# A change to a kernel

A Trainium2 kernel in raw Bass. Each change is traced through the code before it is run; then its result is given, and at the end why.

## The inputs

From the reference program:

~~~python
D_MODEL = 1024
BATCH = 1
SEQ = 512
DEPTH = 2
CHUNK = 64
HEAD_DIM = 64
ROT_DIM = HEAD_DIM // 4
ROPE_THETA = 500000.0
N_HEADS_A = 6
N_HEADS_B = 5
N_HEADS_C = 5
WIDTH_A = N_HEADS_A * HEAD_DIM
WIDTH_B = N_HEADS_B * HEAD_DIM
WIDTH_C = N_HEADS_C * HEAD_DIM
MIX_WIDTH = WIDTH_A + WIDTH_B + WIDTH_C
IDX_HEADS = 8
IDX_DIM = 64
TOPK_MAX = 256
PREV_CHUNKS = 8
BAND = (PREV_CHUNKS + 1) * CHUNK
REL_CLIP = 128
Q_BLOCK = 128
N_BRANCH = 3
FFN_HIDDEN = -(-8 * D_MODEL // (3 * 256)) * 256
RMS_EPS = 1e-6
FORGET_BIAS_LO = 2.0
FORGET_BIAS_HI = 6.0
SPLIT_SIZES = (WIDTH_A, WIDTH_A, WIDTH_A, IDX_HEADS * IDX_DIM, IDX_DIM, IDX_HEADS,
               3 * WIDTH_B, 3 * WIDTH_C, N_HEADS_C, N_BRANCH * D_MODEL)
IN_WIDTH = sum(SPLIT_SIZES)
CTX_LEN = 256
GRID_W = 64
POOL_WIDTH = 512
POOL_WINDOWS = (2, 4, 8, 16)
POOL_GROUPS = len(POOL_WINDOWS)
POOL_GC = POOL_WIDTH // POOL_GROUPS
N_HEADS = 4
V_DIM = 2 * HEAD_DIM
QK_WIDTH = N_HEADS * 2 * HEAD_DIM
ROPE_BASE = 10000.0
def setup_inputs(seed=0):
    out = dict(first_inputs(seed))
    for name, value in second_inputs(seed + 1).items():
        if name != "x":
            out[name + "_2"] = value
    return out
def setup_inputs(seed=0):
    import zlib
    import numpy as np
    out = dict(_drawn_inputs(seed))
    spreads = {}
    factors = {'ada_b': 3.679,
     'norm1_g': 4.099,
     'rel_bias': 3.373,
     'g_mix_2': 7.047,
     'g_mlp_2': 3.836,
     'lam_q2_2': 5.216,
     'g_subln_2': 8.0}
    for name, (base, spread) in spreads.items():
        noise = np.random.default_rng([zlib.crc32(name.encode()), seed]).standard_normal(out[name].shape)
        drawn = base * np.exp(spread * noise) if base else spread * noise
        out[name] = __import__('jax').numpy.asarray(drawn.astype(out[name].dtype))
    for name, factor in factors.items():
        out[name] = (out[name] * factor).astype(out[name].dtype)
    return out
~~~

## The kernel

This version passes the check below. Parts that the changes do not touch are left out, as marked.

~~~python
from contextlib import ExitStack
import numpy as np
import concourse.bass as bass
from concourse import mybir
from concourse.alu_op_type import AluOpType as ALU
F32 = mybir.dt.float32
F32R = mybir.dt.float32r
BF16 = mybir.dt.bfloat16
I32 = mybir.dt.int32
ACT = mybir.ActivationFunctionType
AX = mybir.AxisListType
P = 128
# ... lines 13 to 36 left out
TILE_OF = {("A", "q"): 0, ("A", "k"): 3, ("A", "v"): 6, ("B", "q"): 14, ("B", "k"): 16, ("B", "v"): 18,
# ... lines 38 to 46 left out
DEPTH = 2
# ... lines 48 to 54 left out
HEADS = {"A": HA, "B": HB, "C": HC}
HEAD_ORDER = {"A": tuple(range(HA)), "B": tuple(range(HB)), "C": (4, 0, 1, 2, 3)}
LAST_VALUES = {"A": ("A", 2), "B": ("B", 1), "C": ("C", 2)}
# ... lines 58 to 71 left out
    def at(self, *key):
        return self.sem, self.counts.get(key, self.step)
class Map:
    def __init__(self, nc, at):
        self.nc, self.at = nc, at
    def take(self, name, shape, dt=F32):
        size = int(np.prod(shape[1:])) * (2 if dt == BF16 else 4)
        t = self.nc.alloc_sbuf_tensor_at(name, shape, dt, offset=self.at)
        self.at += -(-size // 32) * 32
        return t
def ada_groups():
    def slots(layer, j0, j1):
        return [(layer + j // 24, j % 24) for j in range(j0, j1)]
    g = {"start": slots(0, 0, 8)}
    for l in range(DEPTH):
        g["norm1", l] = slots(l, 8, 10 if l else 8)
        g["rope", l] = slots(l, 10 if l else 8, 14)
        g["A", l] = slots(l, 14, 22)
        g["B", l] = slots(l, 22, 30)
# ... lines 91 to 105 stand in the diff
          2: (("p", 2), ("q", 3), ("k", 3), ("u", 1)), 3: (("u", 0), ("end", 0))}
FILL = {"index": [("A", "q", c) for c in range(3)],
        "top": [("A", which, c) for which in "vk" for c in range(3)] + [("B", "v", 0), ("B", "v", 1), ("B", "q", 0)],
        "A": [("B", "q", 1), ("B", "k", 0), ("B", "k", 1)],
        "B": ([("C", "v", c) for c in range(3)] + [("C", "q", 2), ("C", "k", 2), ("C", "q", 0), ("C", "q", 1), ("C", "k", 0),
                                                  ("C", "fcol", 0), ("C", "k", 1)]),
        "C": [("gate", "", g) for g in range(6)]}
FILL_BANKS = {"index": (7, 5, 6), "top": (0, 1, 2, 3), "A": (4, 5), "B": (4, 5), "C": (4, 5)}
FORGET_AT = {("v", 2): "absolute", ("q", 2): "log", ("k", 2): "sum", ("k", 1): "columns"}
ROPE_ORDER = (0, 3, 1, 4, 2, 5)
STEPS2 = {"q": KT, "k": KT + 4, "u": KT, "p": 1, "v": 3 * KT, "end": 16}
SPLIT2_AT = {0: 4, 1: 5, 2: 3, 3: 2, 6: 6, 7: 1, 10: 0}
OUT2_AT = {3: 4, 4: 5, 7: 3, 8: 2, 9: 6, 11: 1, 13: 0}
CENTRE_IN = {("q", 2): 3, ("v", 1): 2, ("u", 0): 1}
PART2 = {"u": 0, "q": 1, "k": 2}
OUT2_ORDER = (4, 5, 6, 3, 2, 1, 0, 7)
# ... lines 122 to 138 left out
def out_tile(kind, h):
    return 5 if h == 4 and kind != "A" else {"A": 0, "B": 3, "C": 6}[kind] + h // 2
def tile_kind(kind, t):
    return "C" if (kind, t) == ("B", 2) else kind
def pace(steps, total, slots):
    done = 0
    for i in range(slots):
        for _ in range(done, (i + 1) * total // slots):
            next(steps)
        done = (i + 1) * total // slots
        if i == slots - 1:
            for _ in steps:
# ... lines 151 to 154 left out
def slab_order(a):
    order = []
    def ada_slot(layer, j):
        order.append((("ada", layer, j), KT, 256,
                      [(slice(0, KT), slice(0, 256), P, rows_of(a["ada_w"][layer], 0, KT, j * 256, 256))]))
    def ada(group):
        for layer, j in ADA[group]:
            ada_slot(layer, j)
    def matrix(key, w, c0, cols, kt=KT, r0=0):
        order.append((key, kt, cols, [(slice(0, kt), slice(0, cols), P, rows_of(w, r0, kt, c0, cols))]))
    ada("start")
    for l in range(DEPTH):
# ... lines 167 to 169 left out
        def ada_some(group, j0, j1):
            for slot in ADA[group, l][j0:j1]:
                ada_slot(*slot)
        matrix((l, "qi", 0), wi, TQI * P, 256)
        matrix((l, "ki"), wi, TKI * P, P)
        ada(("norm1", l))
        matrix((l, "qi", 1), wi, TQI * P + 256, 256)
        part("A", "q", 0)
        part("A", "q", 1)
        part("A", "v", 0)
        part("A", "v", 1)
        ada_some("rope", 0, 1)
        part("A", "k", 0)
        ada_some("rope", 1, 3)
        part("A", "k", 1)
        ada_some("rope", 3, 4)
        part("B", "v", 0)
        ada_some("rope", 4, 6)
        part("B", "q", 0)
        part("B", "k", 0)
        ada_some("A", 0, 8)
        part("C", "v", 0)
        part("C", "v", 1)
        ada_some("B", 0, 2)
        part("C", "q", 1)
        part("C", "k", 1)
        ada_some("B", 2, 4)
        part("C", "q", 0)
        ada_some("B", 4, 6)
        part("C", "k", 0)
        ada_some("B", 6, 8)
# ... lines 201 to 210 left out
        for t0, nt in CHUNKS1:
            for t in range(t0, t0 + nt):
                order.append(((l, "ffn", t), KT, 256,
                              [(slice(0, KT), slice(0, P), P, rows_of(a["w_ffn_in"][l], 0, KT, t * P, P)),
                               (slice(0, KT), slice(P, 2 * P), P, rows_of(a["w_ffn_in"][l], 0, KT, t * P + FFN, P))]))
                if t == 1:
                    ada(("norm2", l))
                if l == DEPTH - 1 and 2 <= t < 2 + len(ADA["feed", l]):
                    ada_slot(*ADA["feed", l][t - 2])
            for i in range(4):
                matrix((l, "down", t0, i), a["w_ffn_out"][l], i * 256, 256, kt=nt, r0=t0 * P)
    for L in range(DEPTH):
        w = a["w_in_2"][L]
        def qk_slab(n):
            order.append(((L, "qk", n), KT, 256,
                          [(slice(0, KT), slice(0, P), P, rows_of(w, 0, KT, POOLW + n * P, P)),
# ... lines 227 to 232 stand in the diff
        matrix((L, "v2", 1), w, 3 * POOLW + 256, 256)
        qk_slab(3)
        matrix((L, "u", 0), w, 0, 256)
        for i in range(4):
            matrix((L, "out2", i), a["w_out_2"][L], i * 256, 256)
        for chunk in range(DFF // D):
            for i in range(5):
# ... lines 240 to 247 stand in the diff
                        ada_slot(*slot)
            for i in range(4):
                matrix((L, "down2", chunk, i), a["w_mlp2_2"][L], i * 256, 256, r0=chunk * D)
    return order
def program(nc, counts, a):
    tensor, vector, scalar, gpsimd, sync = nc.tensor, nc.vector, nc.scalar, nc.gpsimd, nc.sync
    scope = ExitStack()
    def signal(name, step=1):
        return Signal(nc, scope, name, counts, step)
    top = Map(nc, SBUF0)
    X = top.take("x", [P, KT, TA])
    raw = top.take("raw_weights", [P, RAW, SLOT])
    whi = top.take("weights_hi", [P, 2, SLOT], F32R)
    wlo = top.take("weights_lo", [P, 2, SLOT], F32R)
    cst = top.take("constants", [P, 6, P])
# ... lines 263 to 266 left out
    ada_bias = top.take("ada_bias", [P, 2 * DEPTH, 48])
# ... lines 268 to 346 left out
    psum = scope.enter_context(nc.psum_tensor("psum", [P, 8 * 512], F32))
    bank = [psum[:, 512 * n:512 * n + 512] for n in range(8)]
# ... lines 349 to 355 left out
    for n, (key, kt, cols, pieces) in enumerate(order):
        slab[key] = (n % RAW, n_split % 2, kt, cols)
        n_split += key[0] != "ada"
    arrived = [signal(f"weights_arrived{r}", 16) for r in range(RAW)]
    loaded = {n: signal(f"loaded_{n}", 16) for n in
              ("cond", "const", "causal", "ada_bias", "pos", "rope", "x", "ctx", "negsel", "cols", "diagonals", "g1",
# ... lines 362 to 365 left out
    ada_row, ada_col = signal("ada_row_done"), signal("ada_columns_done")
# ... lines 367 to 369 left out
    ada_moved, probs, probt_out, biased = (signal(n) for n in ("ada_row_out", "probabilities", "prob_t_out", "bias_made"))
    o_hi, hid_hi, act_misc = signal("o_rounded"), signal("hidden_rounded"), signal("act_aside")
    paired, inverted, scaled, h_lo = (signal(n) for n in ("squares_paired", "inverted", "scaled", "h_split"))
    mod_done, roped, indexed, found = (signal(n) for n in ("mod_done", "roped", "indexed", "found"))
# ... lines 374 to 379 left out
        at = 0 if work.shape[-1] == TA else TC
        return work[:, n, x0 - at:x1 - at]
    def queries(kind, t):
        return q_b[:, t, :] if kind == "B" and t < 2 else qk[:, t, :]
    def keys(kind, t):
        return k_b[:, t, :] if kind == "B" and t < 2 else qk[:, 3 + t, :]
    def values_of(kind, c):
        if kind == "B" and c < 2:
            return X[:, :, c * P:c * P + P].rearrange("p (n a) d -> p n a d", a=2)[:, :, 0, :]
        return val[:, :, c * P:c * P + P]
    def staged(kind, c):
        return staging_c[:, c % 2, :] if kind == "C" else soft[:, 3 + (c + 3 * (kind == "B")) % 2, :]
# ... lines 392 to 399 left out
    def sync_engine():
        for n, (key, kt, cols, pieces) in enumerate(order):
            r = n % RAW
            view = raw[:, r, 0:kt * cols].rearrange("p (k n) -> p k n", k=kt)
            if n >= RAW and order[n - RAW][0][0] == "ada":
# ... lines 405 to 415 left out
    def gpsimd_engine():
        used = [None, None]
        for n, (key, kt, cols, pieces) in enumerate(order):
            if key[0] == "ada":
# ... lines 420 to 432 left out
    def tensor_engine():
        free = [dve_misc.at("init")] * 8
        tensor.wait_ge(*loaded["const"].at())
        tensor.wait_ge(*loaded["negsel"].at())
        def ada_steps(name, l=None):
            rounds = ada_rounds(ADA[name if l is None else (name, l)])
            bk, cols = ADA_BANKS[name]
            if not rounds:
                return
            def columns(r):
                layer, j = rounds[r][-1]
                tensor.wait_ge(*ada_moved.at(layer, j))
                if r == 0:
                    tensor.wait_ge(*free[cols])
                for h in range(2):
                    at = 3 * ROUND * (2 * r + h)
                    ins = tensor.matmul(bank[cols][:, at:at + 3 * ROUND], ada_rows[:, r % 2, h * P:h * P + P],
                                        sel[:, 0:3 * ROUND], start=r == 0 and h == 0,
                                        stop=r == len(rounds) - 1 and h == 1, skip_group_check=True)
                ins.then_inc(*ada_col.up(layer, j))
                for slot in rounds[r]:
                    ada_col.note(*slot)
            for rnd, slots in enumerate(rounds):
                for c, (layer, j) in enumerate(slots):
                    r = slab["ada", layer, j][0]
                    view = raw[:, r, 0:KT * 256].rearrange("p (k n) -> p k n", k=KT)
                    tensor.wait_ge(*arrived[r].at("ada", layer, j))
                    if c == 0:
                        tensor.wait_ge(*free[bk])
                    at = 3 * (ROUND - 1 - c)
                    for kk in range(2):
                        for g in range(4):
                            ins = tensor.matmul(bank[bk][32 * g:32 * g + 32, 0:256], cond[:, 4 * kk + g, at:at + 32],
                                                view[:, 4 * kk + g, :], start=c == 0 and kk == 0,
                                                stop=c == len(slots) - 1 and kk == 1, tile_position=(0, 32 * g))
                    ins.then_inc(*ada_row.up("ada", layer, j))
                    if c == 0 and rnd:
                        columns(rnd - 1)
                    yield
                free[bk] = ada_moved.at(*slots[-1])
            columns(len(rounds) - 1)
            yield
            free[cols] = mod_done.at(name, l)
        def finish(steps):
            for _ in steps:
                pass
        def product(out, stationary, moving, first, last, shared=False):
            (sh, sl), (mh, ml) = stationary, moving
            tensor.matmul(out, sh, mh, start=first, stop=False, skip_group_check=shared)
            tensor.matmul(out, sh, ml, start=False, stop=False, skip_group_check=shared)
            return tensor.matmul(out, sl, mh, start=False, stop=last, skip_group_check=shared)
        def split_slab(key):
            _, r, kt, cols = slab[key]
            tensor.wait_ge(*split.at(*key, 0))
            second_half[kt // 2] = split.at(*key, 1)
            return tuple(w[:, r, 0:kt * cols].rearrange("p (k n) -> p k n", k=kt) for w in (whi, wlo))
        pending, second_half = {}, {}
        def linear(key, w, c, h, cuts, banks, rows=None, k0=0):
# ... lines 491 to 504 left out
        def wide(keys, w, h, cuts, banks):
# ... lines 506 to 508 left out
            for k in range(KT):
# ... lines 510 to 513 left out
                places = iter(banks)
# ... lines 515 to 535 left out
            ins.then_inc(*meaned.up(which, l))
            free[6] = rooted.at(which, l)
        def spread_root(which, l, s, columns, n, ready):
            tensor.wait_ge(*ready)
            tensor.wait_ge(*free[7 - s])
            for j in range(n // P):
                ins = tensor.matmul(bank[7 - s][:, j * P:j * P + P], columns[:, j:j + 1].to_broadcast((P, P)), ident,
                                    start=True, stop=True)
            ins.then_inc(*spread.up(which, l, s))
        def spread_roots(segs, which, l):
            for s, (x0, x1, h0, m) in enumerate(segs):
                spread_root(which, l, s, roots[s], x1 - x0, inverted.at(which, l))
                free[7 - s] = scaled.at(which, l, s, KT - 1)
        def norm_parts(segs, which, l):
            for k in range(KT):
                pending[k] = [h_lo.at(which, l, s, k) for s in range(len(segs))]
# ... lines 552 to 558 stand in the diff
                spread_roots(segs, which, l)
                next(steps, None)
            held["modulation"] = steps
            if which != "final":
                norm_parts(segs, which, l)
        def enter(segs):
            out = [bank[7][:, 0:4], bank[7][:, 4:8]]
            spread_root("in1", 0, 1, roots[1], TC, inverted.at("ctx1", 0))
            free[6] = scaled.at("in1", 0, 1, KT - 1)
            tensor.wait_ge(*free[7])
            tensor.wait_ge(*paired.at("final1", None, 0, KT - 2))
            tile_sums(out[0], work1, 0, TC, TA, True, False)
            tensor.wait_ge(*paired.at("in1", 0, 0, KT - 2))
            tile_sums(out[1], work2, 0, TC, TA, False, False)
            tensor.wait_ge(*squared.at("final1", None, 0, KT - 1))
            tile_sums(out[0], work1, 1, TC, TA, False, False)
# ... lines 575 to 584 left out
        late, held = [], {}
        def tile1(l, kind, which, c, bk):
# ... lines 587 to 590 left out
            if first:
                held["slab"] = split_slab(slab_key)
            hi, lo = held["slab"]
# ... lines 594 to 631 left out
        def index(l):
# ... lines 633 to 638 left out
            finish(held["modulation"])
# ... lines 640 to 683 left out
        def top(l):
            steps = ada_steps("rope", l)
            turns = iter(ROPE_ORDER)
            for n, (kind, which, c, bk) in enumerate(fill_banks("top")):
                for k, _ in enumerate(tile1(l, kind, which, c, bk)):
                    if (kind, which, c) in (("B", "v", 1), ("B", "q", 0)) and k in (0, 3, 6):
                        t = next(turns)
                        swap(qk[:, t, :], T, 4 + t // 3, (l, "A", t), perm, moved.at(l, "A", "qk"[t // 3], t % 3))
                if n >= 2:
                    next(steps, None)
            finish(steps)
        def attend(l, kind):
            heads = HEADS[kind]
            units = [(h, i) for h in HEAD_ORDER[kind] for i in range(TT)]
            def scores(u):
                h, i = units[u]
                w, bk = (i + 1) * P, u % 2
                if i == 0:
                    tensor.wait_ge(*padded.at(l, kind, h))
                    tensor.wait_ge(*(roped.at(l, "A", 3 + h // 2) if kind == "A" else
# ... lines 704 to 713 left out
                if kind == "A":
# ... lines 715 to 718 left out
                elif kind == "B":
# ... lines 720 to 734 left out
            def values(u):
                (h, i), q = units[u], u % 2
                tensor.wait_ge(*probt_out.at(l, kind, u))
                if i == 0:
                    tensor.wait_ge(*free[3])
                    if (kind, h) == ("B", 4):
# ... lines 741 to 747 left out
            steps = ada_steps(kind, l) if kind != "C" else iter(())
            fill = pace(fill1(l, kind), fill_steps(kind), len(units) + 2)
            scores(0)
            for u in range(len(units) + 2):
# ... lines 752 to 761 left out
                if u % 5 in (1, 3):
                    next(steps, None)
            finish(steps)
# ... lines 765 to 803 left out
        def feed(l):
            trickle = ada_steps("feed", l) if l == DEPTH - 1 else iter(())
            for t0, nt in CHUNKS1:
                for t in range(t0, t0 + nt):
                    q = t % 2
                    w = split_slab((l, "ffn", t))
                    if t == 0:
                        wide([(l, "ffn", 0, 0), (l, "ffn", 0, 1)], w, (hh, hl), [[(0, T)]] * 2, [0, 1])
                        finish(held["modulation"])
# ... lines 813 to 819 left out
                if l == DEPTH - 1 and t0 == CHUNKS1[-1][0]:
# ... lines 821 to 823 left out
        def first_layer(l):
            norm([(TC, TA, 0, 0)], work1, "norm1", l)
# ... lines 826 to 831 left out
            norm([(TC, TA, 0, 0)], work_out, "norm2", l)
            feed(l)
        def attend2(L, last, segs, value_tile, swap2):
            units = units2(last)
            per = len(units) // NH2
            ring, held = 0, {}
# ... lines 838 to 919 left out
            def out_part(i, k):
                if k == OUT2_ORDER[0]:
                    held["out2", i] = split_slab((L, "out2", i))
# ... lines 923 to 926 left out
                hi, lo = held["out2", i]
# ... lines 928 to 941 left out
            def extra(n):
                nonlocal ring
                late = []
                for kind, m in TILES2[n]:
# ... lines 946 to 966 left out
                    else:
                        part = PART2[kind]
                        slab_key, c = ((L, "u", m // 2), m % 2) if kind == "u" else ((L, "qk", m), part - 1)
                        if kind == "q" or (kind, m % 2) == ("u", 1):
                            held[slab_key] = split_slab(slab_key)
                        hi, lo = held[slab_key]
# ... lines 973 to 1013 left out
        def second_layer(L):
            last = L == DEPTH - 1
# ... lines 1016 to 1022 left out
                                  (hi[:, k, :], lo[:, k, :]), k == 0, k == KT - 1)
                    if k == KT - 1:
                        ins.then_inc(*tile.up(L, "v2", half, n))
                        free[bk] = moved.at(L, "v2", half, n)
                    if k % 2:
                        yield
            def swap2(part, n, bk):
                swap((q_t, k_t)[part - 1][:, n, TC:TA], T, bk, (L, "2", part, n), perm2,
                     moved.at(L, "in2", part, n, "tok"))
                free[bk] = roped.at(L, "2", part, n)
            both = [(TC, TA, TC, 1), (0, TC, 0, 2)]
            if L:
                norm(both, work2, "in1", L)
            else:
                enter(both)
            segs = [TOK] if last else [CTX, TOK]
# ... lines 1039 to 1044 stand in the diff
            tensor.wait_ge(*loaded["axial"].at())
            free[0] = free[1] = moved.at(L, "in2", 1, 0)
            free[2] = free[3] = moved.at(L, "in2", 2, 0)
            w = split_slab((L, "v2", 0))
            for n in range(TA // P):
                for _ in value_tile(0, n, w, 4 + n % 2):
                    pass
                if n in (1, 3):
                    swap2(1 + n // 2, 0, 1 if n == 1 else 3)
            tile.note("slab", L, "v2", 0)
            attend2(L, last, segs, value_tile, swap2)
            outs = [(TC, TA, 1, TC)] if last else [(TC, TA, 1, TC), (0, TC, 2, 0)]
            residual(("out2",), L, (gh, gl), outs, {}, 2)
            norm([(TC, TA, TC, 1)] if last else [(TC, TA, TC, 1), (0, TC, 0, 2)], work2, "in2", L)
            for chunk in range(DFF // D):
                if chunk == 0:
                    trickle = ada_steps("gm", L)
                elif chunk == 1 and not last:
                    trickle = ada_steps("up2", L)
                for i in range(4):
                    w = split_slab((L, "up2", chunk, i))
# ... lines 1066 to 1071 stand in the diff
                        if (chunk, i) != (0, 0):
                            linear((L, "up2", chunk, n), w, c * P, (gh, gl), segs, banks)
                        if chunk or n >= 2:
                            next(trickle, None)
                        for s, bk in enumerate(banks):
                            free[bk] = hid_lo.at(L, "2", chunk, n, s)
                    tile.note("slab", L, "up2", chunk, i)
                if chunk in (0, DFF // D - 1):
                    finish(trickle)
                residual(("down2", chunk), L, (uh2, ul2), outs,
                         {n: [hid_lo.at(L, "2", chunk, n)] for n in range(KT)})
        tensor.wait_ge(*dve_misc.at("cond"))
        start = ada_steps("start")
        for _ in range(ROUND - 1):
            next(start)
        sums([(TC, TA, 0, 0)], work1, "norm1", 0)
        next(start)
        spread_roots([(TC, TA, 0, 0)], "norm1", 0)
        finish(start)
        for l in range(DEPTH):
            first_layer(l)
        for L in range(DEPTH):
# ... lines 1094 to 1102 left out
    def scalar_engine():
# ... lines 1104 to 1112 left out
        scalar.dma_start(small[:, 0, 0:2], a["rope_cols"]).then_inc(*loaded["rope"].up())
# ... lines 1114 to 1116 left out
        def ada_steps(name, l=None):
            bk, cols = ADA_BANKS[name]
            for r, slots in enumerate(ada_rounds(ADA[name if l is None else (name, l)])):
                for _ in slots:
                    yield
                scalar.wait_ge(*ada_row.at("ada", *slots[-1]))
                scalar.copy(ada_rows[:, r % 2, :], bank[bk][:, 0:256]).then_inc(*ada_moved.up(*slots[-1]))
                for slot in slots:
                    ada_moved.note(*slot)
            yield
        def finish(steps):
            for _ in steps:
                pass
# ... lines 1130 to 1136 left out
                                  ACT.Square, scale=scale).then_inc(*squared.up(which, l, s, k))
        def root(segs, which, l):
            n = sum(x1 - x0 for x0, x1, h0, m in segs) // P
            scalar.wait_ge(*meaned.at(which, l))
            scalar.activation(small[:, 9:11, :].rearrange("p a c -> p (a c)")[:, 0:n], bank[6][:, 256:256 + n], ACT.Sqrt,
                              bias=eps[:, 0:1]).then_inc(*rooted.up(which, l))
        def enter_root():
            scalar.wait_ge(*meaned.at("in1", 0))
            scalar.activation(root1, bank[7][:, 0:4], ACT.Sqrt, bias=eps[:, 0:1]).then_inc(*rooted.up("final1"))
            scalar.wait_ge(*dve_misc.at("mean2"))
            scalar.activation(root2, root2, ACT.Sqrt, bias=eps[:, 0:1]).then_inc(*rooted.up("in1", 0))
        def norm(segs, which, l, hi):
            if (which, l) == ("in1", 0):
                enter_root()
            elif (which, l) != ("norm1", 0):
# ... lines 1152 to 1158 stand in the diff
                    scalar.activation(hi[:, k, h0:h0 + x1 - x0], bank[4 + n % 2][:, 0:x1 - x0], ACT.Identity,
                                      bias=col[:, 1, k, m:m + 1]).then_inc(*h_hi.up(which, l, s, k))
                    n += 1
        def index(l):
            qi = [val[:].rearrange("p n c -> p (n c)")[:, T * n:T * n + T] for n in range(3)] + [frow[:, 0, :]]
            relu, ki = soft[:, 3:5, :], soft[:, 5, :]
            def move_query(n, bk):
                scalar.wait_ge(*tile.at(l, "qi", n))
                scalar.activation(qi[n], bank[bk][:, :], ACT.Identity,
                                  bias=bt[:, TQI + n:TQI + n + 1]).then_inc(*moved.up(l, "qi", n))
            scalar.wait_ge(*h_lo.at("norm1", l, 0, KT - 1))
            move_query(0, 0)
            move_query(1, 1)
            scalar.wait_ge(*tile.at(l, "ki"))
            scalar.activation(ki, bank[2][:, :], ACT.Identity, bias=bt[:, TKI:TKI + 1]).then_inc(*moved.up(l, "ki"))
            scalar.activation(z, bank[2][heads_c, :], ACT.Identity, bias=bt[heads_c, TKI:TKI + 1]).then_inc(*moved.up(l, "f"))
# ... lines 1175 to 1191 left out
        def move_tile1(l, kind, which, c, bk):
# ... lines 1193 to 1204 left out
            else:
                if (kind, c) == ("A", 0):
                    scalar.wait_ge(*indexed.at(l, HI * (TT - 1) - 1))
                elif kind == "B" and c < 2:
                    scalar.wait_ge(*turned.at(l, "A", "v", c + 1))
# ... lines 1210 to 1234 left out
        def top(l):
            steps = ada_steps("rope", l)
            fill = fill1(l, "top")
            for n in range(len(FILL["top"])):
                for k in range(KT):
                    next(fill)
                if n >= 2:
                    next(steps, None)
            finish(steps)
        def attend(l, kind):
            heads = HEADS[kind]
            units = [(h, i) for h in HEAD_ORDER[kind] for i in range(TT)]
            def bias(u):
                (h, i), q = units[u], u % 2
                w = (i + 1) * P
                if i == 0:
                    scalar.wait_ge(*aside.at(l, "nf", h))
                    if u == 0:
                        scalar.wait_ge(*dve_misc.at(l, "fcol"))
                        scalar.wait_ge(*maxed.at(l, "B", HB * TT - 1))
# ... lines 1255 to 1258 left out
            def exponential(u):
                w, q, bk = (units[u][1] + 1) * P, u % 2, u % 2
                nm, rs = stat[:, u % 4, 0:1], stat[:, u % 4, 1:2]
                src, scale = bank[bk][:, 0:w], 1.0 if kind == "A" else -1.0
# ... lines 1263 to 1279 left out
            def pad(n):
# ... lines 1281 to 1283 left out
                if kind == "A":
                    scalar.wait_ge(*zeroed.at(l))
                    scalar.wait_ge(*roped.at(l, "A", h // 2))
# ... lines 1287 to 1290 left out
                elif kind != "A":
# ... lines 1292 to 1295 left out
            steps = ada_steps(kind, l) if kind != "C" else iter(())
            fill = pace(fill1(l, kind), fill_steps(kind), len(units) + 2)
            pad(0)
            if kind == "A":
# ... lines 1300 to 1302 left out
            for u in range(len(units) + 2):
                if u + 1 < len(units):
                    if kind == "B" and units[u + 1][1] == 1 and units[u + 1][0] + 1 < heads:
# ... lines 1306 to 1317 left out
                if u % 5 in (1, 3):
                    next(steps, None)
            finish(steps)
# ... lines 1321 to 1344 left out
        def feed(l):
            trickle = ada_steps("feed", l) if l == DEPTH - 1 else iter(())
            for t0, nt in CHUNKS1:
                for t in range(t0, t0 + nt):
# ... lines 1349 to 1354 left out
                    else:
                        scalar.wait_ge(*h_lo.at("norm2", l, 0, KT - 1))
# ... lines 1357 to 1361 left out
                if l == DEPTH - 1 and t0 == CHUNKS1[1][0]:
# ... lines 1363 to 1366 left out
        def first_layer(l):
            seg = [(TC, TA, 0, 0)]
            norm(seg, "norm1", l, hh)
# ... lines 1370 to 1375 left out
            for n in range(KT):
                square(n, seg, work_out, "norm2", l, [summed.at(l, "out", n, 0)])
            norm(seg, "norm2", l, hh)
            if l < DEPTH - 1:
                scalar.wait_ge(*dve_misc.at("scales", "norm2", l, 0))
# ... lines 1381 to 1384 left out
            feed(l)
            if l == DEPTH - 1:
                scalar.wait_ge(*meaned.at("ctx1", 0))
                scalar.activation(roots[1], bank[6][:, 256:258], ACT.Sqrt, bias=eps[:, 0:1]).then_inc(*rooted.up("ctx1", 0))
            for n in range(KT):
                key = ("norm1", l + 1) if l < DEPTH - 1 else ("final1", None)
                square(n, seg, work1, *key, [summed.at(l, "down", CHUNKS1[-1][0], n, 0)])
                if l == DEPTH - 1:
                    square(n, seg, work2, "in1", 0, [summed.at(l, "down", CHUNKS1[-1][0], n, 0)])
        def layer_columns2(L):
            scalar.dma_start(pcol2[:], a["cols2"][L]).then_inc(*loaded["cols2"].up(L, 0))
            scalar.dma_start(lamr, a["lam"][L:L + 1].to_broadcast((P, 4, HD))).then_inc(*loaded["cols2"].up(L))
        def lambdas(L):
            scalar.wait_ge(*dve_misc.at(L, "lam"))
            scalar.activation(lams[:, 2:4], lams[:, 0:2], ACT.Exp).then_inc(*act_misc.up(L, "lam"))
        def second_layer(L):
            last = L == DEPTH - 1
            segs = [TOK] if last else [CTX, TOK]
# ... lines 1403 to 1411 stand in the diff
                for (c0, c1), (bk, at) in zip([CTX, TOK] if part == 2 else segs, places):
                    src = bank[bk][:, at:at + c1 - c0]
                    if part == 0:
                        o = PAD if c0 == 0 else 3 * PAD
                        ins = scalar.copy(u_t[:, n, o + c0:o + c1], src)
                    else:
                        ins = scalar.activation((q_t, k_t)[part - 1][:, n, c0:c1], src, ACT.Copy,
                                                scale=HD ** -0.5 if part == 1 else 1.0)
                ins.then_inc(*moved.up(L, "in2", part, n))
                moved.note(L, "in2", part, n, "tok")
            def move_segment(part, n, c0, c1, bk):
                seg, src = "tok" if c0 else "ctx", bank[bk][:, 0:c1 - c0]
                scalar.wait_ge(*tile.at(L, "in2", part, n, seg))
                if part == 0:
                    o = PAD if c0 == 0 else 3 * PAD
# ... lines 1427 to 1450 left out
            for chunk in range(DFF // D):
                if chunk == 0:
                    trickle = ada_steps("gm", L)
                elif chunk == 1 and not last:
                    trickle = ada_steps("up2", L)
                for n in range(KT):
                    if chunk or n >= 2:
                        next(trickle, None)
                    for s, (c0, c1) in enumerate(segs):
                        bk = n % 4 if last else 2 * (n % 3) + s
                        scalar.wait_ge(*tile.at(L, "up2", chunk, n))
                        if count >= 2:
                            scalar.wait_ge(*dve_misc.at(L, "square", count - 2))
                        scalar.activation(sq2[:, count % 2, 0:c1 - c0], bank[bk][:, 0:c1 - c0],
                                          ACT.Relu).then_inc(*moved.up(L, "relu2", chunk, n, s))
                        count += 1
                    for s, (c0, c1) in enumerate(segs):
                        bk = n % 4 if last else 2 * (n % 3) + s
                        scalar.wait_ge(*dve_misc.at(L, "square", count - len(segs) + s))
                        if chunk and not n and not s:
                            scalar.wait_ge(*tile.at(L, "down2", chunk - 1, KT - 1))
                        scalar.copy(uh2[:, n, c0:c1], bank[bk][:, 0:c1 - c0]).then_inc(*hid_hi.up(L, "2", chunk, n, s))
                if chunk in (0, DFF // D - 1):
                    finish(trickle)
# ... lines 1475 to 1609 left out
        for n in range(KT):
            square(n, [(TC, TA, 0, 0)], work1, "norm1", 0, [loaded["x"].at()])
        root([(TC, TA, 0, 0)], "norm1", 0)
        finish(ada_steps("start"))
        scalar.dma_start(gf1[:], a["final1_cols"]).then_inc(*loaded["g1"].up())
        for l in range(DEPTH):
# ... lines 1616 to 1619 left out
        for L in range(DEPTH):
            second_layer(L)
        root([(TC, TA, TC, 1)], "final", None)
    def vector_engine():
# ... lines 1624 to 1636 left out
        def ada_finish(name, l=None):
            rounds = ada_rounds(ADA[name if l is None else (name, l)])
            cols = ADA_BANKS[name][1]
            vector.wait_ge(*ada_col.at(*rounds[-1][-1]))
            for r, slots in enumerate(rounds):
                at, n = 0, len(slots)
                found_columns = bank[cols][:, 6 * ROUND * r:6 * ROUND * r + 6 * ROUND].rearrange(
                    "p (h c m) -> p c h m", h=2, m=3)
                while at < n:
                    (layer, j0), end = slots[at], at + 1
                    while end < n and slots[end] == (layer, j0 + end - at):
                        end += 1
                    j1 = j0 + end - at
                    for m in range(3):
                        ins = vector.tensor_tensor(
                            mod[:, 2 * j0:2 * j1, m].rearrange("p (c h) -> p c h", h=2), found_columns[:, at:end, :, m],
                            ada_bias[:, layer, 2 * j0:2 * j1].rearrange("p (c h) -> p c h", h=2), ALU.add)
                    ins.then_inc(*mod_done.up(name, l))
                    at = end
# ... lines 1656 to 1690 left out
        def norm(segs, which, l, hi, lo):
            if (which, l) == ("in1", 0):
                enter()
            elif (which, l) != ("norm1", 0):
                invert(segs, which, l)
            steps = [(k, s) for k in range(KT) for s in range(len(segs))]
            def scale(n):
                k, s = steps[n]
# ... lines 1699 to 1701 left out
                if n >= 2:
                    vector.wait_ge(*h_lo.at(which, l, steps[n - 2][1], steps[n - 2][0]))
# ... lines 1704 to 1706 left out
            def low(n):
                k, s = steps[n]
# ... lines 1709 to 1714 left out
            for n in range(len(steps) + 1):
                if n < len(steps):
# ... lines 1717 to 1719 left out
        def angles():
            vector.wait_ge(*loaded["rope"].at())
# ... lines 1722 to 1748 left out
        def rope(x, bk, key, ready):
# ... lines 1750 to 1766 left out
        def index(l):
# ... lines 1768 to 1771 left out
            for n in range(2):
                rope(qi[n], n, (l, "qi", n), moved.at(l, "qi", n))
            if ADA["norm1", l]:
                ada_finish("norm1", l)
# ... lines 1776 to 1787 left out
            rope(qi[2], 3, (l, "qi", 2), moved.at(l, "qi", 2))
            rope(qi[3], 2, (l, "qi", 3), moved.at(l, "qi", 3))
# ... lines 1790 to 1827 left out
        def top(l):
# ... lines 1829 to 1832 left out
            for t in ROPE_ORDER:
                rope(qk[:, t, :], 4 + t // 3, (l, "A", t), moved.at(l, "A", "qk"[t // 3], t % 3))
            ada_finish("rope", l)
# ... lines 1836 to 1860 left out
        def attend(l, kind):
# ... lines 1862 to 1872 left out
            def maximum(u):
# ... lines 1874 to 1877 left out
                if kind == "A":
                    ins = vector.tensor_reduce(nm, bank[bk][:, 0:w], AX.X, ALU.max, negate=True)
                else:
                    if kind == "B":
# ... lines 1882 to 1904 left out
            if kind == "B":
                prepare(0)
            for u in range(len(units) + 2):
                if u + 1 < len(units) and kind == "B" and units[u + 1][1] == 0:
# ... lines 1909 to 1916 left out
            if kind != "C":
                ada_finish(kind, l)
# ... lines 1919 to 1956 left out
        def feed(l):
            for t0, nt in CHUNKS1:
                for t in range(t0, t0 + nt):
# ... lines 1960 to 1971 left out
                    if t == 0:
                        ada_finish("norm2", l)
                then = []
                if t0 == CHUNKS1[1][0] and l == DEPTH - 1:
                    ada_finish("feed", l)
# ... lines 1977 to 1979 left out
                if t0 == CHUNKS1[-1][0]:
                    seg = [(TC, TA, 0, 0)]
                    if l < DEPTH - 1:
                        then = [(seg, work1, "norm1", l + 1)]
# ... lines 1984 to 1989 left out
        def norm1_scales(l):
            vector.wait_ge(*mod_done.at(*(("norm2", l - 1) if l else ("start", None))))
            norm_scales(pcol[:, 0:KT], 1, 0, 0, ("norm1", l))
# ... lines 1993 to 2000 left out
        def first_layer(l):
            seg = [(TC, TA, 0, 0)]
            vector.wait_ge(*dve_misc.at(l, "bq"))
            vector.wait_ge(*dve_misc.at("scales", "norm1", l, 0))
            norm(seg, "norm1", l, hh, hl)
# ... lines 2006 to 2010 left out
            vector.wait_ge(*mod_done.at("B", l))
            norm_scales(pcol[:, KT:2 * KT], 4, 3, 0, ("norm2", l))
            residual(("out",), l, 2, seg, [(seg, work_out, "norm2", l)])
            vector.wait_ge(*dve_misc.at("scales", "norm2", l, 0))
            norm(seg, "norm2", l, hh, hl)
            feed(l)
# ... lines 2017 to 2037 left out
            vector.tensor_scalar(lams[:, 5:6], lams[:, 4:5], lam0, -1.0, ALU.add, ALU.mult)
            vector.tensor_scalar(lams[:, 6:7], pcol2[:, 2 * KT + 4:2 * KT + 5], 1.0 - lam0, None,
                                 ALU.mult).then_inc(*dve_misc.up(L, "lam_columns"))
        def second_scales(L):
            vector.wait_ge(*mod_done.at(*(("up2", L - 1) if L else ("norm2", DEPTH - 1))))
            for m in (1, 2):
                norm_scales(pcol2[:, 0:KT], 1, 0, m, ("in1", L))
            if L == 0:
                vector.wait_ge(*dve_misc.at("scales", "in1", 0, 2))
                vector.wait_ge(*loaded["g1"].at())
                vector.tensor_tensor(col[:, 0, :, 1], col[:, 0, :, 1], gf1[:], ALU.mult).then_inc(*dve_misc.up("scales_g1"))
        def second_layer(L):
            last = L == DEPTH - 1
            segs = [TOK] if last else [CTX, TOK]
            both = [(TC, TA, TC, 1), (0, TC, 0, 2)]
            vector.wait_ge(*dve_misc.at("scales", "in1", L, 2) if L else dve_misc.at("scales_g1"))
# ... lines 2054 to 2066 stand in the diff
            vector.wait_ge(*dve_misc.at("scales", "in2", L, 2))
            norm(both[:1] if last else both, "in2", L, gh, gl)
            if not last:
                lambdas(L + 1)
            count = 0
            for chunk in range(DFF // D):
                for n in range(KT):
                    for s, (c0, c1) in enumerate(segs):
                        x = bank[n % 4 if last else 2 * (n % 3) + s][:, 0:c1 - c0]
                        vector.wait_ge(*moved.at(L, "relu2", chunk, n, s))
                        vector.tensor_tensor(x, x, sq2[:, count % 2, 0:c1 - c0],
                                             ALU.mult).then_inc(*dve_misc.up(L, "square", count))
                        count += 1
                    for s, (c0, c1) in enumerate(segs):
                        x = bank[n % 4 if last else 2 * (n % 3) + s][:, 0:c1 - c0]
                        vector.wait_ge(*hid_hi.at(L, "2", chunk, n, s))
                        vector.wait_ge(*dve_misc.at(L, "square", count - len(segs) + s))
# ... lines 2084 to 2089 stand in the diff
                    vector.wait_ge(*mod_done.at("gm", L))
                if chunk == DFF // D - 1:
                    then = [(outs, work2, "final", None) if last else (outs, work2, "in1", L + 1)]
                    if not last:
                        ada_finish("up2", L)
                        second_scales(L + 1)
                residual(("down2", chunk), L, 5, outs, then)
        def centred_mean(L, g, segs):
            s_a, s_b = window[:, 0, :], window[:, 1, :]
            win, u = WINDOWS[g], u_t[:, g, :]
            vector.wait_ge(*moved.at(L, "in2", 0, g))
            vector.wait_ge(*dve_misc.at(L, "zero"))
            if g < 3:
                vector.wait_ge(*dve_misc.at(L, "centred", g + 1))
            vector.tensor_tensor(s_a[:, 1:UPAD], u[:, 0:UPAD - 1], u[:, 1:UPAD],
                                 ALU.add).then_inc(*dve_misc.up(L, "window", g, 1))
# ... lines 2106 to 2131 left out
        def attend2(L, last, segs):
# ... lines 2133 to 2172 left out
            def extra(n):
                nonlocal ring
                late, chain = [], iter(())
# ... lines 2176 to 2236 left out
        for n in range(KT):
            add_square(n, [(TC, TA, 0, 0)], work1, "norm1", 0)
        invert([(TC, TA, 0, 0)], "norm1", 0)
        vector.wait_ge(*loaded["ada_bias"].at())
        ada_finish("start")
        norm1_scales(0)
        vector.wait_ge(*dve_misc.at("sines"))
        for l in range(DEPTH):
            first_layer(l)
        vector.wait_ge(*loaded["axial"].at())
        for L in range(DEPTH):
# ... lines 2248 to 2353 left out
~~~

## The check

Each version is built for the chip and then run in the instruction-level simulator with its race detector on. The run must end, and the outputs must be finite and agree with the reference within bounds. A version can fail by a data race, a semaphore race, a deadlock, NaN or inf, wrong values, a read of memory that it has not written, or a refusal by the build. The simulator fills memory that was never written with NaN and refuses most reads of bytes that still belong to an earlier tile.

## Change 1, to the kernel above

~~~diff
--- before.py
+++ after.py
@@ -91,15 +91,17 @@
         g["norm2", l] = slots(l, 30, 32)
     for L in range(DEPTH):
         n = DEPTH + L
-        g["gm", L] = slots(n, 20, 24)
+        g["in2", L] = slots(n, 20, 22)
+        g["gm", L] = slots(n, 22, 24)
         if L < DEPTH - 1:
-            g["up2", L] = slots(n, 24, 44)
+            g["up2", L] = slots(n, 24, 42)
+            g["in1", L + 1] = slots(n, 42, 44)
     g["feed", DEPTH - 1] = slots(DEPTH, 8, 20)
     return g
 def ada_rounds(group):
     return [group[at:at + ROUND] for at in range(0, len(group), ROUND)]
 ADA = ada_groups()
-ADA_BANKS = {"start": (0, 2), "norm1": (3, 6), "norm2": (3, 6), "rope": (6, 7), "A": (6, 7), "B": (6, 7), "feed": (6, 7),
+ADA_BANKS = {"start": (0, 2), "norm1": (3, 6), "norm2": (3, 6), "in1": (3, 6), "in2": (3, 6), "rope": (6, 7), "A": (6, 7), "B": (6, 7), "feed": (6, 7),
              "gm": (6, 7), "up2": (6, 7)}
 ROUND = 8
 TILES2 = {0: (("q", 1), ("k", 1), ("u", 3), ("u", 2)), 1: (("q", 2), ("k", 2), ("v", 1), ("p", 3)),
@@ -227,6 +229,8 @@
                            (slice(0, KT), slice(P, 2 * P), P, rows_of(w, 0, KT, 2 * POOLW + n * P, P))]))
         qk_slab(0)
         matrix((L, "v2", 0), w, 3 * POOLW, 256)
+        if L:
+            ada(("in1", L))
         qk_slab(1)
         matrix((L, "u", 1), w, 256, 256)
         qk_slab(2)
@@ -240,8 +244,7 @@
                 if i < 4:
                     matrix((L, "up2", chunk, i), a["w_mlp1_2"][L], chunk * D + i * 256, 256)
                 if not chunk and 1 <= i <= 2:
-                    for slot in ADA["gm", L][2 * i - 2:2 * i]:
-                        ada_slot(*slot)
+                    ada(("in2", L) if i == 1 else ("gm", L))
                 if i and chunk and L < DEPTH - 1:
                     at = 8 * (chunk - 1) + 2 * (i - 1)
                     for slot in ADA["up2", L][at:at + 2]:
@@ -552,7 +555,7 @@
             u = [(k, s) for k in range(KT) for s in range(len(segs))]
             free[4], free[5] = h_lo.at(which, l, u[-2][1], u[-2][0]), h_lo.at(which, l, u[-1][1], u[-1][0])
         def norm(segs, work, which, l):
-            steps = ada_steps(which, l) if which in ("norm1", "norm2") else iter(())
+            steps = ada_steps(which, l) if (which, l) in ADA else iter(())
             if (which, l) != ("norm1", 0):
                 sums(segs, work, which, l)
                 next(steps, None)
@@ -1039,6 +1042,7 @@
             w = split_slab((L, "qk", 0))
             wide([(L, "in2", 1, 0), (L, "in2", 2, 0)], w, (gh, gl), [segs, [CTX, TOK]], [1, 2, 3] if last else [0, 1, 2, 3])
             tile.note("slab", L, "qk", 0)
+            finish(held["modulation"] if L else iter(()))
             if not L:
                 spread_root("tokens", None, 0, root1, T, scaled.at("in1", 0, 0, KT - 1))
                 free[7] = dve_misc.at("tokens", KT - 1)
@@ -1066,6 +1070,7 @@
                     if (chunk, i) == (0, 0):
                         wide([(L, "up2", 0, 0), (L, "up2", 0, 1)], w, (gh, gl), [segs] * 2,
                              [0, 1] if last else [0, 1, 2, 3])
+                        finish(held["modulation"])
                     for c in range(2):
                         n = 2 * i + c
                         banks = [n % 4] if last else [2 * (n % 3), 2 * (n % 3) + 1]
@@ -1152,7 +1157,7 @@
                 root(segs, which, l)
             n = 0
             for k in range(KT):
-                if k == 1 and which in ("norm1", "norm2"):
+                if k == 1 and (which, l) in ADA:
                     finish(ada_steps(which, l))
                 for s, (x0, x1, h0, m) in enumerate(segs):
                     scalar.wait_ge(*scaled.at(which, l, s, k))
@@ -1403,9 +1408,8 @@
             both = [(TC, TA, TC, 1), (0, TC, 0, 2)]
             outs = both[:1] if last else both
             norm(both, "in1", L, gh)
-            last_group = ADA["up2", L - 1] if L else ADA["feed", DEPTH - 1]
+            last_group = ADA["in1", L] if L else ADA["feed", DEPTH - 1]
             scalar.wait_ge(*ada_col.at(*last_group[-1]))
-            scalar.wait_ge(*ada_col.at(*last_group[-2]))
             scalar.dma_start(w_pool, a["w_pool_2"][L].rearrange("g c d -> c g d")).then_inc(*loaded["pool"].up(L))
             def move_tile(part, n, places):
                 scalar.wait_ge(*tile.at(L, "in2", part, n))
@@ -2054,13 +2058,15 @@
             norm(both, "in1", L, gh, gl)
             if L == 0:
                 leave()
+            if L:
+                ada_finish("in1", L)
             vector.wait_ge(*h_lo.at("in1", L, 1, KT - 1))
             vector.memset(u_t[:], 0.0).then_inc(*dve_misc.up(L, "zero"))
             rope2(L, 1, 0, 1)
             rope2(L, 2, 0, 3)
             attend2(L, last, segs)
             outs = [(TC, TA, 1, TC)] if last else [(TC, TA, 1, TC), (0, TC, 2, 0)]
-            vector.wait_ge(*mod_done.at(*(("up2", L - 1) if L else ("feed", DEPTH - 1))))
+            vector.wait_ge(*mod_done.at(*(("in1", L) if L else ("feed", DEPTH - 1))))
             for m in (1, 2):
                 norm_scales(pcol2[:, KT:2 * KT], 4, 3, m, ("in2", L))
             residual(("out2",), L, 2, outs, [(outs, work2, "in2", L)])
@@ -2084,6 +2090,8 @@
                         vector.tensor_tensor(ul2[:, n, c0:c1], x, uh2[:, n, c0:c1].bitcast(F32),
                                              ALU.subtract).then_inc(*hid_lo.up(L, "2", chunk, n, s))
                     hid_lo.note(L, "2", chunk, n)
+                    if not chunk and not n:
+                        ada_finish("in2", L)
                 then = []
                 if chunk == 0:
                     ada_finish("gm", L)
~~~

### Trace

1. The hunks in diff order.
 - `ada_groups`: `gm` becomes slots 22..23, new `in2` is 20..21, `up2` is 24..41, new `in1` for L+1 is 42..43.
 - `ADA_BANKS`: `in1` and `in2` get row bank 3 and column bank 6.
 - `slab_order`: `in1` slabs go after `v2 0`; `in2` after up2 slab 1; `gm` after up2 slab 2.
 - tensor `norm`: steps run for any `(which, l) in ADA`.
 - `second_layer` on tensor: `finish(held["modulation"])` after the qk wide, and after the up2 wide.
 - scalar `norm`: the k == 1 finish uses the same test; the guard before the `w_pool` DMA waits on `in1`.
 - vector: `ada_finish("in1", L)`, a changed `mod_done` wait, and `ada_finish("in2", L)` after chunk 0, n 0.

2. Slots. For L = 0, n = 2: slots 20..23 are layer 2, j 20..23; up2 24..41 is layer 3, j 0..17; `in1` 42..43 is layer 3, j 18..19. For L = 1, `in2` is layer 3, j 20..21, and `gm` j 22..23. Each slot has one owner, so no modulation column is lost. Since `ROUND = 8`, each new group is one round. `at = 8 * (chunk - 1) + 2 * (i - 1)` slices past 18 come out empty or short, giving all 18 up2 slots provided the chunks reach them. This closes.

3. Could the moved slabs deadlock the raw ring? At `in2` the order is up2 0, up2 1, in2 a, in2 b, up2 2, gm a, gm b, up2 3. Tensor consumes in2 a and b inside `norm`, before up2 0. Two ordinary slabs stand in front, as in `norm1` (qi 0, ki) and `norm2` (ffn 0, ffn 1). The gpsimd splits of up2 0 and 1 use two halves and need only earlier out2 slabs done. Tensor takes gm a at n = 2 and gm b at n = 3; up2 2 may be split once up2 0 is finished. `RAW` is left out, but no backward dependency shows here.

4. Does the `gm` trickle agree? Tensor: n = 2 slot 22, n = 3 slot 23, n = 4 columns, waiting `ada_moved`. Scalar: n = 2 and n = 3 yield, n = 4 waits `ada_row` of slot 23 (issued at tensor's n = 3) and copies before its n = 4 relu. Neither waits on something behind itself. Banks 6 and 7 lie outside `2 * (n % 3)` and its neighbour, at most 5. Closes.

5. Bank 6 for `in2` at L = 0: two segments, so `spread_root` with s = 1 writes `bank[7 - s]`, bank 6. `spread_roots` then sets `free[6] = scaled.at(which, l, 1, KT - 1)`. The column step does `if r == 0: tensor.wait_ge(*free[cols])` with cols = 6, so it waits for the last scale of segment 1. `held["modulation"]` finishes after the wide, whose last k already needs those scales. No cycle, and the bank is ordered.

6. Vector's `ada_finish("in1", L)` waits `ada_col`, which tensor issues after the qk wide; vector has by then issued every `h_lo` the wide needs. `ada_finish("in2", L)` comes after hid_lo of n = 0, also behind the tensor finish. The changed `mod_done` wait names `in1`, signalled by the same vector program earlier. Scalar's `last_group` guard now waits the sole round's last slot, and `columns` raises `ada_col` once per round and notes the others, so dropping the `[-2]` wait loses nothing for that group. For L = 0 the feed group has 12 slots, rounds of 8 and 4, so both last slots sit in one round.

7. Bank 3 as row bank. In tensor `norm`, the first `next(steps)` issues slot a's matmuls into `bank[bk][32 * g:32 * g + 32, 0:256]`, bk = 3, and the second issues slot b. The generator stops at slot b's `yield`. The line `free[bk] = ada_moved.at(*slots[-1])` stands after the slot loop, so it runs only at the third resume, which is `finish(held["modulation"])`. That call is placed after the wide product. What does the wide write?

8. At L = 0, `in2`: `wide([(L, "up2", 0, 0), (L, "up2", 0, 1)], w, (gh, gl), [segs] * 2, [0, 1] if last else [0, 1, 2, 3])`, with `last` False and segs `[CTX, TOK]`. Four products take banks 0, 1, 2, 3, so the token part of tile n = 1 falls in bank 3. In `in1` at L = 1, `[1, 2, 3] if last` puts the token part of the k tile in bank 3 too. The earlier users differ: the `norm2` wide uses `[0, 1]`, and the printed `norm1` moves read banks 0, 1 and 2.

9. Does anything hold the wide's first bank 3 matmul until the rows are copied out? The scalar read is `scalar.copy(ada_rows[:, r % 2, :], bank[bk][:, 0:256])`, run at `if k == 1 and (which, l) in ADA`, after both h_hi of k = 0. The wide runs `for k in range(KT)` outermost; its k = 0 operands are gated by `pending[0]`, the `h_lo` of k = 0 for each segment. Vector makes these from h_hi of k = 0, which scalar emits before the copy. So k = 0 readiness says nothing about the copy; only h_lo of k = 1 would. Any free-bank wait in the omitted wide lines would read `free[3]`, still the value from before the norm because of step 7. No printed wait connects `ada_moved` to that matmul.

10. The effect: tensor may write bank 3, all four quadrants, columns from 0, while ScalarE reads columns 0:256 of the same bank. The Trainium skill's PSUM page says a TensorE write beside a ScalarE read on one bank and quadrant is a collision that the chip does not arbitrate. The access pair is unordered on every schedule, even where timing puts the copy first. A late copy would also take product values for modulation rows and lose the `in2` columns, but the missing order is met first.

11. Weighing: slots, ring, trickle, bank 6 and the vector waits hold on the printed lines. The one fault is bank 3, first met in L = 0 at the up2 wide and again in L = 1 at the qk wide. No cyclic wait appears, so the run should get that far, and the race detector should report tensor's bank 3 write against the scalar copy of the modulation rows. The omitted middle of `wide` is the remaining uncertainty. The forecast is a data race.

Verdict before the run: it fails with a data race (chance of passing: 7 in 100).

### Result

The version failed with a data race.

~~~text
PsumBankConflict: PSUM bank conflict (core 0): PE WRITE(psum) and the earlier Activation READ(psum) both use PSUM bank 3, partitions 0-31, and nothing orders them: the earlier instruction is Activation instruction #999 and engine PE is only synchronized with Activation instructions through #998.
Prior Instruction I-23974 : ACT TensorCopy wait:S[ada_row_done]>=70 out=[dt.float32@ada_rows_58_set:[[512, 128], [1, 256]]] in=[dt.float32@psum_set+1536:[[4096, 128], [1, 256]]]  update:S[ada_row_out]++1
Current Instruction I-14731 :  PE Matmult out=[dt.float32@psum_set+1536:[[4096, 128], [1, 512]]] in=[dt.float32r@h2_hi_101_set+256:[[6144, 128], [1, 512]], dt.float32r@weights_hi_51_set+128:[[4096, 128], [1, 128]]] start_tensor_calc=True stop_tensor_calc=False tile_size=(128, 128) tile_position=(0, 0) 
~~~

## Trying a fix

Steps 7 to 9 found this fault. Activation #999 is the `in2` row copy of L = 0: its count 70 is 68 earlier slots plus two. The PE write at `psum_set+1536` is the up2 wide's token product. The qk wide at L = 1 has the same slip; both need an `ada_moved` wait.

~~~diff
--- before.py
+++ after.py
@@ -1041,4 +1041,6 @@
             segs = [TOK] if last else [CTX, TOK]
             w = split_slab((L, "qk", 0))
+            if L:
+                tensor.wait_ge(*ada_moved.at(*ADA["in1", L][-1]))
             wide([(L, "in2", 1, 0), (L, "in2", 2, 0)], w, (gh, gl), [segs, [CTX, TOK]], [1, 2, 3] if last else [0, 1, 2, 3])
             tile.note("slab", L, "qk", 0)
@@ -1069,4 +1071,5 @@
                     w = split_slab((L, "up2", chunk, i))
                     if (chunk, i) == (0, 0):
+                        tensor.wait_ge(*ada_moved.at(*ADA["in2", L][-1]))
                         wide([(L, "up2", 0, 0), (L, "up2", 0, 1)], w, (gh, gl), [segs] * 2,
                              [0, 1] if last else [0, 1, 2, 3])
~~~

Both waits put the ScalarE copy out of bank 3 before any matmul of the wide. The copy needs only the row matmuls and the k = 0 scaling, which tensor has already fed through `spread_roots`, so no cycle arises. The column step still follows the wide and touches bank 6. The remaining risk is a second fault behind the first, in left-out bank or buffer uses at L = 1; the printed lines show none, so a pass is likely. Chance of passing: 86 in 100.

The patched version passed the check.

The pass confirms that ordering the row copy before the product removes the report, with no cycle and no second fault shown. Neither hunk was run alone, so the need for the `in1` wait rests on the code. The patch cures the fault but adds more order than needed: products in banks 0 to 2 also wait, and the `in2` wait is unneeded at L = 1, whose wide takes `[0, 1]`. The patched version was not run on a chip.

## Why change 1 failed

A product may open a bank that held modulation rows only after the ScalarE copy of those rows. By the Trainium skill's PSUM page, a TensorE write overlapping a ScalarE read in one bank and quadrant is a hardware error with wrong data, so a chip would be exposed too. Before the change, the `norm2` product used banks `[0, 1]`, and the printed `norm1` moves read 0, 1 and 2.

The trace in hindsight. The forecast of a data race was right. Step 7 decided it, by placing the `free[bk]` update in `finish`, after the wide product; steps 8 and 9 supplied bank 3 and showed that k = 0 readiness does not cover the copy. The reported pair is the L = 0 up2 product, which step 11 placed first. Steps 3 and 9 leaned on left-out lines: `RAW` and the gpsimd splits, and any free-bank wait inside `wide`. The failing run shows that nothing in `wide` ordered this pair; whether it holds a bank wait stays open. The second site that step 8 named, the L = 1 qk product in bank 3, is not the reported one. The patched version orders both sites by direct waits on `ada_moved`.

To carry over. When a generator-driven step is reused with new neighbours, check at which resume its bank-release record is updated, and whether a product using that bank is issued before that resume with no other wait that orders it after the bank's last reader.
